# A change to a kernel

A Trainium2 kernel in Tile. Each change is traced through the code before it is run; then its result is given, and at the end why.

## The inputs

From the reference program:

~~~python
D_MODEL = 1024
BATCH = 1
SEQ = 1024
DEPTH = 1
N_META = 16
D_MIX = D_MODEL
D_ATTN = D_MIX // 2
D_CONV = D_MIX - D_ATTN
ATTN_HEADS = 4
HEAD_DIM = D_ATTN // (2 * ATTN_HEADS)
V_HEAD_DIM = 2 * HEAD_DIM
ROPE_DIM = HEAD_DIM // 4
ROPE_THETA = 500000.0
CONV_WIDTH = 31
D_FF = 4 * D_MODEL
Q_BLOCK = 128
EPS = 1e-6
N_Q_COLS = ATTN_HEADS * 2 * HEAD_DIM
N_K_COLS = ATTN_HEADS * 2 * HEAD_DIM
N_V_COLS = ATTN_HEADS * V_HEAD_DIM
N_C_COLS = 2 * D_CONV
D_IN = N_Q_COLS + N_K_COLS + N_V_COLS + N_C_COLS
kernel_name = "hymba_diffattn_conformer_hybrid"
_drawn_inputs = setup_inputs
def setup_inputs(seed: int = 0) -> dict:
    key = jax.random.key(seed)
    ks = jax.random.split(key, 20)
    f = jnp.float32
    n = lambda k, shape, s: (jax.random.normal(k, shape, f) * s).astype(f)
    return {
        "x": n(ks[0], (BATCH, SEQ, D_MODEL), 1.0),
        "meta_tokens": n(ks[1], (N_META, D_MODEL), 1.0),
        "norm1_gain": 1.0 + n(ks[2], (DEPTH, D_MODEL), 0.02),
        "w_in": n(ks[3], (DEPTH, D_MODEL, D_IN), D_MODEL ** -0.5),
        "q_norm_gain": 1.0 + n(ks[4], (DEPTH, HEAD_DIM), 0.02),
        "k_norm_gain": 1.0 + n(ks[5], (DEPTH, HEAD_DIM), 0.02),
        "lambda_q1": n(ks[6], (DEPTH, HEAD_DIM), 0.1),
        "lambda_k1": n(ks[7], (DEPTH, HEAD_DIM), 0.1),
        "lambda_q2": n(ks[8], (DEPTH, HEAD_DIM), 0.1),
        "lambda_k2": n(ks[9], (DEPTH, HEAD_DIM), 0.1),
        "subln_gain": 1.0 + n(ks[10], (DEPTH, V_HEAD_DIM), 0.02),
        "conv_w": n(ks[11], (DEPTH, CONV_WIDTH, D_CONV), CONV_WIDTH ** -0.5),
        "conv_b": n(ks[12], (DEPTH, D_CONV), 0.02),
        "conv_ln_gain": 1.0 + n(ks[13], (DEPTH, D_CONV), 0.02),
        "conv_ln_bias": n(ks[14], (DEPTH, D_CONV), 0.02),
        "w_out": n(ks[15], (DEPTH, D_MIX, D_MODEL), D_MIX ** -0.5),
        "norm2_gain": 1.0 + n(ks[16], (DEPTH, D_MODEL), 0.02),
        "w_up": n(ks[17], (DEPTH, D_MODEL, D_FF), D_MODEL ** -0.5),
        "w_down": n(ks[18], (DEPTH, D_FF, D_MODEL), D_FF ** -0.5),
    }
def setup_inputs(seed=0):
    import zlib
    import numpy as np
    out = dict(_drawn_inputs(seed))
    spreads = {}
    factors = {'norm1_gain': 2.851,
     'q_norm_gain': 6.126,
     'k_norm_gain': 5.251,
     'lambda_q1': 4.294,
     'lambda_k2': 8.0,
     'subln_gain': 5.054,
     'conv_b': 4.123,
     'conv_ln_gain': 6.486,
     'conv_ln_bias': 7.658,
     'norm2_gain': 3.51}
    for name, (base, spread) in spreads.items():
        noise = np.random.default_rng([zlib.crc32(name.encode()), seed]).standard_normal(out[name].shape)
        drawn = base * np.exp(spread * noise) if base else spread * noise
        out[name] = __import__('jax').numpy.asarray(drawn.astype(out[name].dtype))
    for name, factor in factors.items():
        out[name] = (out[name] * factor).astype(out[name].dtype)
    return out
~~~

## The kernel

This version passes the check below.

~~~python
import math
from contextlib import ExitStack
import concourse.bass as bass
import concourse.tile as tile
from concourse import mybir
from concourse.masks import make_identity
from concourse._compat import with_exitstack
F32 = mybir.dt.float32
F32R = mybir.dt.float32r
BF16 = mybir.dt.bfloat16
AF = mybir.ActivationFunctionType
ALU = mybir.AluOpType
AX = mybir.AxisListType
P = 128
D = 1024
NT = 8
NMETA = 16
NPOS = NMETA + NT * P
NH = 4
HD = 64
TAPS = 31
NF = 4096
EPS = 1e-6
NSLOT = 8
MASKED = -1e30
LATER = -200000
LOOK = 2
UQB = 3
FIN = 3
VPOS = 3
SPOS = (4, 6)
APOS = 1
CACT = [-5] * 4 + [-3] * 4
VBANK = "xsxxxxxxx"
C0 = 3
CS = 1.0
W0 = 18
AOUT = (19, 22, 23, 24, 28, 29, 30, 31)
KLAG = 1
KACT = False
YD = 4
LNA = (0, 1, 2, 3, 4, 5, 6, 7)
LNS = (0, 2)
CSP = 3
BLAG = 1
PRI = -150
WG = (True, True)
QG = False
WR = 2
@with_exitstack
def hybrid_layer_kernel(
    ctx: ExitStack,
    tc: tile.TileContext,
    x: bass.AP,
    meta: bass.AP,
    w_in: bass.AP,
    q_gain: bass.AP,
    k_gain: bass.AP,
    lams: bass.AP,
    cols: bass.AP,
    taps: bass.AP,
    rope: bass.AP,
    ngains: bass.AP,
    w_out: bass.AP,
    w_up: bass.AP,
    w_down: bass.AP,
    out: bass.AP,
):
    nc = tc.nc
    V, S, T, G = nc.vector, nc.scalar, nc.tensor, nc.gpsimd
    cp = ctx.enter_context(tc.tile_pool(name="cp", bufs=1))
    sp = ctx.enter_context(tc.tile_pool(name="sp", bufs=3))
    big = ctx.enter_context(tc.tile_pool(name="big", bufs=NSLOT))
    dr = ctx.enter_context(tc.tile_pool(name="dr", bufs=1, space=bass.MemoryType.DRAM))
    trp = ctx.enter_context(tc.tile_pool(name="trp", bufs=2, space=bass.MemoryType.PSUM))
    ps_a = tc.tile_pool(name="ps_a", bufs=6, space=bass.MemoryType.PSUM, reuse_waits="tile")
    pa = ps_a.__enter__()
    def slot(shape, dt, name):
        return big.tile(shape, dt, tag="slot", name=name)
    def tmp(shape, dt, name):
        return sp.tile(shape, dt, tag="tmp", name=name, bufs=4)
    def small(shape, name, bufs=2):
        return sp.tile(shape, F32, tag=name, name=name, bufs=bufs)
    def tr_bank(name):
        return trp.tile([P, 4, P], F32, tag="tr", name=name)
    RS = G
    warm = cp.tile([P, 1], F32, tag="warm", name="warm")
    G.memset(warm, 0.0)
    S.activation(warm, warm, AF.Exp)
    ident = cp.tile([P, P], F32, tag="ident", name="ident")
    make_identity(nc, ident)
    identb = cp.tile([P, P], BF16, tag="identb", name="identb")
    V.tensor_copy(identb, ident)
    maskb = cp.tile([P, P], BF16, tag="maskb", name="maskb")
    G.memset(maskb, 0.0)
    G.affine_select(out=maskb, in_=maskb, compare_op=ALU.is_ge, fill=MASKED, base=0,
                    pattern=[[-1, P]], channel_multiplier=1)
    mhalf = cp.tile([P, 8], F32, tag="mhalf", name="mhalf")
    G.memset(mhalf, -0.5)
    def rsqrt_of(dst, ss, eps):
        parts, n = ss.shape
        ms = small([P, 8], "ms", 4)[:parts, :n]
        RS.tensor_scalar(ms, ss, eps, None, ALU.add)
        G.tensor_tensor(out=dst, in0=ms, in1=mhalf[:parts, :n], op=ALU.pow)
    def split(hi, lo, src, eng=None):
        S.activation(hi, src, AF.Copy)
        (eng or V).tensor_tensor(out=lo, in0=src, in1=hi.bitcast(F32), op=ALU.subtract)
    def load_row(w, src, k, gain=None, eng=None):
        raw = sp.tile([P, 512], F32, tag="raw", name="raw", bufs=4)
        nc.sync.dma_start(raw, src[k * P:(k + 1) * P, :])
        if gain is None:
            split(w[:, 0, k, :], w[:, 1, k, :], raw, eng)
        else:
            g = gain[:, k:k + 1]
            S.activation(w[:, 0, k, :], raw, AF.Identity, scale=g)
            V.scalar_tensor_tensor(w[:, 1, k, :], raw, g, w[:, 0, k, :].bitcast(F32), ALU.mult, ALU.subtract)
    def load_half(src, name, gain=None, pool=None):
        w = (pool or wpool[0]).tile([P, 2, 4, 512], F32R, tag="slot", name=name)
        for k in range(4):
            load_row(w, src, k, gain)
        return w
    def load_in(g, pools=(None, None)):
        return [load_half(w_in[512 * hf:512 * hf + 512, 512 * g:512 * g + 512], f"w{g}{hf}",
                          gains[:, 0, 4 * hf:4 * hf + 4], pools[hf]) for hf in range(2)]
    wpool = [None]
    wp_a = tc.tile_pool(name="wp_a", bufs=2, reuse_waits="tile")
    wpool[0] = wp_a.__enter__()
    yt_pool = tc.tile_pool(name="yt_pool", bufs=1, side="right", reuse_waits="tile")
    ytp = yt_pool.__enter__()
    cv_pool = tc.tile_pool(name="cv_pool", bufs=1, side="right", reuse_waits="tile")
    cvp = cv_pool.__enter__()
    xm = cp.tile([P, 8, 48], F32R, tag="xm", name="xm")
    G.memset(xm.bitcast(F32), 0.0)
    mraw = slot([NMETA, D], F32, "mraw")
    nc.sync.dma_start(mraw, meta)
    xs = [slot([P, 4, D], F32, f"xs{g}") for g in range(2)]
    for t in range(2):
        nc.sync.dma_start(xs[0][:, t, :], x[t * P:(t + 1) * P, :])
    gains = cp.tile([P, 2, 8], F32, tag="gains", name="gains")
    nc.sync.dma_start(gains, ngains)
    xT = []
    for c in range(4):
        xT.append(slot([P, 2, 8, 260], F32R, f"xT{c}"))
    def xcol(t):
        return 4 + P * (t % 2)
    def norm_tile(src, parts, dst):
        ss = small([P, 1], "ss")
        junk = sp.tile([P, D], BF16, tag="tmp", name="junk", bufs=4)
        S.activation(junk[:parts, :], src, AF.Square, accum_out=ss[:parts])
        rs = small([P, 1], "rs")
        rsqrt_of(rs[:parts], ss[:parts], D * EPS)
        V.tensor_scalar(src, src, rs[:parts, 0:1], D ** 0.5, ALU.mult, ALU.mult)
        for hf in range(2):
            bank = tr_bank("xtr")
            for q in range(4):
                k = hf * 4 + q
                T.transpose(bank[:, q, :parts], src[:, k * P:(k + 1) * P], ident[:parts, :parts])
            dst(hf, bank)
    def meta_dst(hf, bank):
        ks = slice(4 * hf, 4 * hf + 4)
        split(xm[:, ks, 0:NMETA], xm[:, ks, 32:32 + NMETA], bank[:, :, :NMETA])
    norm_tile(mraw, NMETA, meta_dst)
    xmf = xm.bitcast(F32)
    for c in range(4):
        for part in range(2):
            o = 32 * part + 4 * c
            V.tensor_copy(xT[c][:, part, :, 0:4], xmf[:, :, o:o + 4])
    def x_tile(t):
        def tok_dst(hf, bank):
            c0 = xcol(t)
            split(xT[t // 2][:, 0, 4 * hf:4 * hf + 4, c0:c0 + P],
                  xT[t // 2][:, 1, 4 * hf:4 * hf + 4, c0:c0 + P], bank)
        norm_tile(xs[t // 4][:, t % 4, :], P, tok_dst)
    x_tile(0)
    x_tile(1)
    wu = [load_in(3)]
    for t in range(2, 8):
        nc.sync.dma_start(xs[t // 4][:, t % 4, :], x[t * P:(t + 1) * P, :])
    for t in range(2, 8):
        x_tile(t)
    cvec = cp.tile([P, 4, 4], F32, tag="cvec", name="cvec")
    nc.sync.dma_start(cvec, cols)
    cw = cvp.tile([P, 4, TAPS], F32, tag="cw", name="cw")
    nc.sync.dma_start(cw, taps)
    V.tensor_scalar(cw, cw, 0.5, None, ALU.mult)
    lnh = cp.tile([P, 2, 4], F32, tag="lnh", name="lnh")
    V.tensor_scalar(lnh[:, 0, :], cvec[:, :, 1], 0.5, None, ALU.mult)
    V.tensor_scalar(lnh[:, 1, :], cvec[:, :, 2], 0.5, None, ALU.mult)
    gsub = cp.tile([P, 1], F32, tag="gsub", name="gsub")
    V.tensor_scalar(gsub, cvec[:, 0, 3:4], (1.0 - 0.2) * P ** 0.5, None, ALU.mult)
    gq = tmp([P, HD], F32, "gq")
    gk = tmp([P, HD], F32, "gk")
    nc.sync.dma_start(gq, q_gain.partition_broadcast(P))
    nc.sync.dma_start(gk, k_gain.partition_broadcast(P))
    rtab = tmp([P, 9, 2, 8], F32, "rtab")
    nc.sync.dma_start(rtab, rope)
    tab_pool = tc.tile_pool(name="tab_pool", bufs=1, side="right", reuse_waits="tile")
    tbp = tab_pool.__enter__()
    qtab = tbp.tile([P, 9, 2, 16], F32, tag="qtab", name="qtab")
    ktab = tbp.tile([P, 9, 2, 16], F32, tag="ktab", name="ktab")
    for tab, g in ((qtab, gq), (ktab, gk)):
        for half in range(2):
            gh = g[:, 8 * half:8 * half + 8].unsqueeze(1).broadcast_to([P, 9, 8])
            V.tensor_tensor(out=tab[:, :, 0, 8 * half:8 * half + 8], in0=rtab[:, :, 0, :], in1=gh, op=ALU.mult)
            V.tensor_tensor(out=tab[:, :, 1, 8 * half:8 * half + 8], in0=rtab[:, :, 1, :], in1=gh, op=ALU.mult)
        V.tensor_scalar(tab[:, :, 1, 8:16], tab[:, :, 1, 8:16], -1.0, None, ALU.mult)
    V.tensor_scalar(qtab, qtab, HD ** 0.5, None, ALU.mult)
    gqk = cp.tile([P, HD], F32, tag="gqk", name="gqk")
    V.memset(gqk, 1.0)
    V.tensor_tensor(out=gqk[:, 16:], in0=gq[:, 16:], in1=gk[:, 16:], op=ALU.mult)
    V.tensor_scalar(gqk[:, 16:], gqk[:, 16:], HD ** 0.5, None, ALU.mult)
    lraw = tmp([P, 4, HD], F32, "lraw")
    nc.sync.dma_start(lraw, lams.partition_broadcast(P))
    lpr = tmp([P, 2, HD], F32, "lpr")
    V.tensor_tensor(out=lpr, in0=lraw[:, 0:2, :], in1=lraw[:, 2:4, :], op=ALU.mult)
    lsum = cp.tile([P, 2], F32, tag="lsum", name="lsum")
    V.tensor_reduce(lsum, lpr, axis=AX.X, op=ALU.add)
    lexp = cp.tile([P, 2], F32, tag="lexp", name="lexp")
    S.activation(lexp, lsum, AF.Exp)
    nlam = cp.tile([P, 1], F32, tag="nlam", name="nlam")
    V.tensor_tensor(out=nlam, in0=lexp[:, 1:2], in1=lexp[:, 0:1], op=ALU.subtract)
    V.tensor_scalar(nlam, nlam, -(0.8 - 0.6 * math.exp(-0.3 * 0)), None, ALU.add)
    NK = NPOS // 2
    KO = NMETA // 2
    csum = cvp.tile([P, 4, 15], F32, tag="csum", name="csum")
    V.tensor_tensor(out=csum, in0=cw[:, :, 30:1:-2], in1=cw[:, :, 29::-2], op=ALU.add)
    cb2 = cvp.tile([P, 4], F32, tag="cb2", name="cb2")
    V.tensor_scalar(cb2, cvec[:, :, 0], 2.0, None, ALU.mult)
    yt = ytp.tile([P, 4, NPOS], F32, tag="yt", name="yt")
    def fir(dst, src, k0, tap, n, bias, ka, kb):
        if bias is None:
            S.activation(dst[:, ka - k0:kb - k0], src[:, ka:kb], AF.Copy, scale=tap(0))
        else:
            S.activation(dst[:, ka - k0:kb - k0], src[:, ka:kb], AF.Identity, bias=bias, scale=tap(0))
        for d in range(1, n):
            lo = max(ka, d)
            o = dst[:, lo - k0:kb - k0]
            V.scalar_tensor_tensor(o, src[:, lo - d:kb - d], tap(d), o, ALU.mult, ALU.add)
    cab = {}
    def conv_taps(j, ka, kb, which):
        hb = yt[:, j, :].rearrange("p (s k) -> p s k", s=2)
        def even(d):
            return cw[:, j, TAPS - 1 - 2 * d:TAPS - 2 * d]
        def odd(d):
            return cw[:, j, TAPS - 2 - 2 * d:TAPS - 1 - 2 * d]
        def both(d):
            return csum[:, j, d:d + 1] if d < 15 else even(d)
        with tc.high_priority(offset=LATER):
            if ka == 0:
                cab[j] = [cvp.tile([P, NK - KO + o], F32, tag=n, name=n) for n, o in (("ca", 0), ("cb", 1), ("cc", 0))]
            ca, cb, cc = cab[j]
            if "a" in which:
                fir(ca, hb[:, 0, :], KO, even, 16, cvec[:, j, 0:1], max(ka, KO), kb)
            if "b" in which:
                fir(cb, hb[:, 1, :], KO - 1, odd, 15, None, max(ka, KO - 1), kb)
            if "c" in which:
                xs_ = cvp.tile([P, NK], F32, tag="cx", name="cx")
                V.tensor_tensor(out=xs_, in0=hb[:, 0, :], in1=hb[:, 1, :], op=ALU.add)
                fir(cc, xs_, KO, both, 16, cb2[:, j:j + 1], KO, NK)
                y = yt[:, j, 0:D].rearrange("p (k s) -> p k s", s=2)
                V.tensor_tensor(out=y[:, :, 0], in0=ca, in1=cb[:, 0:NK - KO], op=ALU.add)
                V.tensor_tensor(out=cc, in0=cc, in1=ca, op=ALU.subtract)
                V.tensor_tensor(out=y[:, :, 1], in0=cc, in1=cb[:, 1:], op=ALU.subtract)
    def three(ps, st, mv, first, last):
        T.matmul(ps, st[0], mv[0], start=first, stop=False)
        T.matmul(ps, st[0], mv[1], start=False, stop=False)
        T.matmul(ps, st[1], mv[0], start=False, stop=last)
    for jp in range(2):
        if jp == 0:
            wu.append(load_in(4, (big, big)))
            wk_ = load_in(1, (big, None))
        w = wu[jp]
        order = [(0, 0), (0, 1)] if jp == 0 else []
        order += [(c, jj) for jj in range(2) for c in range(4) if (c, jj) not in order]
        for c, jj in order:
            pu = []
            for ag in range(2):
                ps = pa.tile([P, 512], F32, tag="mm", name="pu")[:, :260]
                f0 = 256 * jj + P * ag
                for k in range(8):
                    wk = w[k // 4]
                    three(ps, (wk[:, 0, k % 4, f0:f0 + P], wk[:, 1, k % 4, f0:f0 + P]),
                          (xT[c][:, 0, k, :], xT[c][:, 1, k, :]), k == 0, k == 7)
                pu.append(ps)
            th = tmp([P, 260], F32, "th")
            S.activation(th, pu[1], AF.Tanh, scale=0.5)
            for n0, n1, k0 in ((4, 260, KO + P * c), (0, 4, 2 * c)):
                dst = yt[:, 2 * jp + jj, :].rearrange("p (s k) -> p k s", s=2)[:, k0:k0 + (n1 - n0) // 2, :]
                V.scalar_tensor_tensor(dst, th[:, n0:n1].rearrange("p (k s) -> p k s", s=2), 1.0,
                                       pu[0][:, n0:n1].rearrange("p (k s) -> p k s", s=2), ALU.add, ALU.mult)
            j = 2 * jp + jj
            if c == 3:
                conv_taps(j, 0, NK, "abc")
    def proj(w, t, bank=None):
        if bank is None:
            bank = pa.tile([P, 512], F32, tag="mm", name="pq")
        if t is None:
            for k in range(8):
                wk = w[k // 4]
                for part in range(2):
                    T.matmul(bank[:48, :], xm[:, k, :], wk[:, part, k % 4, :],
                             start=k == 0 and part == 0, stop=k == 7 and part == 1)
            both = tmp([P, 512], F32, "pm")[:NMETA, :]
            S.activation(both, bank[32:32 + NMETA, :], AF.Copy)
            V.tensor_tensor(out=both, in0=both, in1=bank[:NMETA, :], op=ALU.add)
            return both
        for k in range(8):
            c0 = xcol(t)
            st = (xT[t // 2][:, 0, k, c0:c0 + P], xT[t // 2][:, 1, k, c0:c0 + P])
            wk = w[k // 4]
            three(bank, st, (wk[:, 0, k % 4, :], wk[:, 1, k % 4, :]), k == 0, k == 7)
        return bank
    def sumsq(ps, n):
        ss = small([P, 8], "ss8")
        for g in range(8):
            junk = sp.tile([P, HD], BF16, tag="junk", name="junk3", bufs=2)
            S.activation(junk[:n], ps[:, g * HD:(g + 1) * HD], AF.Square, accum_out=ss[:n, g:g + 1])
        return ss
    def rope_inplace(v, tab, tt, n):
        m1 = tmp([P, 2, 8, 2, 8], F32, "rot")
        V.tensor_tensor(out=m1[:n].rearrange("p a g h d -> p a g (h d)"),
                        in0=v[:, :, 0:16].unsqueeze(1).broadcast_to([n, 2, 8, 16]),
                        in1=tab[:n, tt].unsqueeze(2).broadcast_to([n, 2, 8, 16]), op=ALU.mult)
        V.tensor_tensor(out=v[:, :, 0:16].rearrange("p g (h d) -> p g h d", h=2),
                        in0=m1[:n, 0], in1=m1[:n, 1, :, ::-1, :], op=ALU.add)
    kst = [slot([P, 4, NPOS], F32R, f"kst{hp}") for hp in range(2)]
    kpend = []
    kn_pool = tc.tile_pool(name="kn_pool", bufs=2, side="right", reuse_waits="tile")
    knp = kn_pool.__enter__()
    def k_front(tt):
        n = NMETA if tt == 0 else P
        ps = proj(wk_, None if tt == 0 else tt - 1)
        ss = sumsq(ps, n)
        rk = small([P, 8], "rk")
        rsqrt_of(rk[:n], ss[:n], HD * EPS)
        kn = knp.tile([P, 512], F32, tag="kn", name="kn", bufs=KLAG + 1)[:n]
        kv = kn.rearrange("p (g d) -> p g d", d=HD)
        if KACT:
            for g in range(8):
                S.activation(kv[:, g, :], ps[:, g * HD:(g + 1) * HD], AF.Identity, scale=rk[:n, g:g + 1])
        else:
            V.tensor_tensor(out=kv, in0=ps.rearrange("p (g d) -> p g d", d=HD),
                            in1=rk[:n].unsqueeze(2).broadcast_to([n, 8, HD]), op=ALU.mult)
        rope_inplace(kv, ktab, tt, n)
        return tt, kn
    def k_back(tt, kn):
        n = NMETA if tt == 0 else P
        c0 = 0 if tt == 0 else NMETA + P * (tt - 1)
        for hp in range(2):
            kt = knp.tile([P, 2, 4, HD], F32R, tag="kt", name="kt", bufs=2)[:n]
            src = kn.rearrange("p (a h c d) -> p a h c d", a=2, h=2, c=2)[:, hp]
            split(kt[:, :, 0::3, :], kt[:, :, 1:3, :], src)
            bank = tr_bank("ktr")
            ktf = kt.bitcast(F32).rearrange("p h b d -> p (h b d)")
            for q in range(4):
                T.transpose(bank[:, q, :n], ktf[:, q * P:(q + 1) * P], ident[:n, :n])
            S.activation(kst[hp][:, :, c0:c0 + n], bank[:, :, :n], AF.Copy)
    for tt in range(9 + KLAG):
        if tt < 9:
            kpend.append(k_front(tt))
        if tt >= KLAG:
            k_back(*kpend.pop(0))
    kn_pool.__exit__(None, None, None)
    wq_ = load_in(0, (None, big))
    qs = slot([P, NT, 512], F32, "qs")
    r8 = cp.tile([P, NT, 8], F32, tag="r8", name="r8")
    for t in range(NT):
        ps = proj(wq_, t)
        ss = sumsq(ps, P)
        rsqrt_of(r8[:, t, :], ss, HD * EPS)
        qv = qs[:, t, :].rearrange("p (g d) -> p g d", d=HD)
        V.tensor_tensor(out=qv, in0=ps.rearrange("p (g d) -> p g d", d=HD),
                        in1=gqk.unsqueeze(1).broadcast_to([P, 8, HD]), op=ALU.mult)
        V.tensor_tensor(out=qv[:, :, 0:1], in0=qv[:, :, 0:1], in1=qv[:, :, 0:1], op=ALU.max)
        rope_inplace(qv, qtab, t + 1, P)
    wv_ = load_in(2)
    vs, mc = [], []
    ps_a.__exit__(None, None, None)
    tab_pool.__exit__(None, None, None)
    cv_pool.__exit__(None, None, None)
    ps_b = tc.tile_pool(name="ps_b", bufs=2, space=bass.MemoryType.PSUM, reuse_waits="tile")
    pb = ps_b.__enter__()
    st_pool = tc.tile_pool(name="st_pool", bufs=1, side="right", reuse_waits="tile")
    stp = st_pool.__enter__()
    def xbank(name):
        return pb.tile([P, 4, P], F32, tag="x", name=name, bufs=2).rearrange("p a b -> p (a b)")
    def vbank(t):
        if VBANK[t] == "x":
            return xbank("pv")
        return pb.tile([P, 1024], F32, tag="s", name="pv")[:, :512]
    state = {}
    def conv_norm(t):
        cs = slice(t * P, (t + 1) * P)
        if t in LNS:
            bank = pb.tile([P, 8, P], F32, tag="s", name="ctrs")[:, 0:4, :]
        else:
            bank = tr_bank("ctr")
        for j in range(4):
            T.transpose(bank[:, j, :], yt[:, j, cs], ident)
        flat = bank.rearrange("p a b -> p (a b)")
        st6 = small([P, 6], "st6")
        V.bn_stats(st6, flat)
        mv = small([P, 2], "mv")
        V.bn_aggr(mv, st6)
        rs = small([P, 1], "rs")
        rsqrt_of(rs, mv[:, 1:2], EPS)
        if t in LNA:
            nm = small([P, 1], "nm")
            V.scalar_tensor_tensor(nm, mv[:, 0:1], -1.0, rs, ALU.mult, ALU.mult)
            S.activation(yt[:, :, cs], bank, AF.Identity, bias=nm[:, 0:1], scale=rs[:, 0:1])
        else:
            V.tensor_scalar(yt[:, :, cs], bank, mv[:, 0:1], rs[:, 0:1], ALU.subtract, ALU.mult)
    def conv_act(hf, j):
        if j == 0:
            mc.append(slot([P, 2, 4, 512], F32R, f"mc{hf}"))
        bank = tr_bank("ctr2")
        for q in range(4):
            t = 4 * hf + q
            T.transpose(bank[:, q, :], yt[:, j, t * P:(t + 1) * P], ident)
        flat = bank.rearrange("p a b -> p (a b)")
        y = tmp([P, 512], F32, "y")
        if j < YD:
            V.tensor_scalar(y, flat, lnh[:, 0, j:j + 1], lnh[:, 1, j:j + 1], ALU.mult, ALU.add)
        else:
            S.activation(y, flat, AF.Identity, bias=lnh[:, 1, j:j + 1], scale=lnh[:, 0, j:j + 1])
        th = tmp([P, 512], F32, "th2")
        S.activation(th, y, AF.Tanh)
        V.scalar_tensor_tensor(y, th, 1.0, y, ALU.add, ALU.mult)
        split(mc[hf][:, 0, j, :], mc[hf][:, 1, j, :], y)
    ma = [None, None]
    l0s = small([P, NT, NH], "l0s", bufs=1)
    def qstack(i, h, pool=None):
        qt = sp.tile([P, 384], F32R, tag="raw", name="qt", bufs=4)
        qsrc = qs[:, i, h * P:(h + 1) * P].rearrange("p (c d) -> p c d", c=2)
        qt_dup = qt[:, 0:256].rearrange("p (c b d) -> p c b d", c=2, b=2)
        qt_lo = qt[:, 256:384].rearrange("p (c d) -> p c d", c=2)
        S.activation(qt_dup, qsrc.unsqueeze(2).broadcast_to([P, 2, 2, HD]), AF.Copy)
        (G if QG else V).tensor_tensor(out=qt_lo, in0=qsrc, in1=qt_dup[:, :, 0, :].bitcast(F32), op=ALU.subtract)
        qtf = qt.bitcast(F32)
        bank = pb.tile([P, 4, P], F32, tag="x", name="qtr", bufs=2)
        for q in range(3):
            T.transpose(bank[:, q, :], qtf[:, q * P:(q + 1) * P], ident)
        uq = pool.tile([P, 3, P], F32R, tag=f"uq{h}", name=f"uq{h}") if pool else ap.tile([P, 3, P], F32R, tag="uq", name="uq", bufs=UQB)
        S.activation(uq, bank[:, 0:3, :], AF.Copy)
        return uq, bank
    def scores(i, h, uq, bank, pool=None):
        nkeys = NMETA + P * (i + 1)
        n = 4 * (7 - i) + h
        if n < 2:
            pt = pool.tile([P, 2, NPOS], F32, tag=f"pt{n}", name=f"pt{n}")
        elif n % 3 == 2:
            pt = ap.tile([P, 2, NPOS], F32, tag="pt", name="pt", bufs=1)
        else:
            pt = late_pools["pt"].tile([P, 2, NPOS], F32, tag="pt", name="pt", bufs=2)
        l1 = small([P, 1], "l1", 4)
        lead = NMETA if nkeys > 1024 else 0
        nmain = nkeys - lead
        def score(ps, c, k0, k1):
            kt = kst[h // 2][:, 2 * (h % 2) + c, :]
            rows = slice(64 * c, 64 * c + 64)
            diag = k1 == nkeys
            T.matmul(ps, uq[:, c, :], kt[:, k0:k1], start=True, stop=False)
            T.matmul(ps, uq[rows, 2, :], kt[rows, k0:k1], start=False, stop=not diag)
            if diag:
                T.matmul(ps[:, k1 - k0 - P:k1 - k0], identb, maskb, start=False, stop=True)
        for c in range(2):
            g = 2 * h + c
            lsum_ = l0s[:, i, h:h + 1] if c == 0 else l1
            if lead:
                msp = bank[:, 3, lead * c:lead * c + lead]
                score(msp, c, 0, lead)
                msb = small([P, NMETA], "msb", 4)
                V.tensor_copy(msb, msp)
                mxm = small([P, 1], "mxm", 4)
                V.tensor_reduce(mxm, msb, axis=AX.X, op=ALU.max)
            sps = pb.tile([P, 1024], F32, tag="s", name="sps")
            if nmain <= 512:
                base = 0
                score(sps[:, 0:nmain], c, lead, nkeys)
            else:
                hfw = nmain // 2
                base = 512 - hfw
                score(sps[:, base:512], c, lead, lead + hfw)
                score(sps[:, 512:512 + hfw], c, lead + hfw, nkeys)
            smain = sps[:, base:base + nmain]
            mx = small([P, 1], "mx", 4)
            bias = small([P, 1], "bias", 4)
            V.tensor_reduce(mx, smain, axis=AX.X, op=ALU.max)
            if lead:
                V.tensor_tensor(out=mx, in0=mx, in1=mxm, op=ALU.max)
            V.scalar_tensor_tensor(bias, mx, -1.0, r8[:, i, g:g + 1], ALU.mult, ALU.mult)
            S.activation(pt[:, c, lead:nkeys], smain, AF.Exp, bias=bias[:, 0:1], scale=r8[:, i, g:g + 1],
                         accum_out=lsum_)
            if lead:
                le = small([P, 1], "le")
                S.activation(pt[:, c, 0:lead], msb, AF.Exp, bias=bias[:, 0:1], scale=r8[:, i, g:g + 1],
                             accum_out=le)
                V.tensor_tensor(out=lsum_, in0=lsum_, in1=le, op=ALU.add)
        return pt, l1
    def mix(i, h, pt, l1):
        nkeys = NMETA + P * (i + 1)
        rc = small([P, 1], "rc")
        V.reciprocal(rc, l1)
        V.scalar_tensor_tensor(rc, l0s[:, i, h:h + 1], nlam[:, 0:1], rc, ALU.mult, ALU.mult)
        a = pt[:, 0, 0:nkeys]
        V.scalar_tensor_tensor(a, pt[:, 1, 0:nkeys], rc[:, 0:1], a, ALU.mult, ALU.add)
        u = ap.tile([P, 2, 9, P], F32R, tag="u", name="u")
        groups = [[0]] + [list(range(b, min(b + 4, i + 2))) for b in range(1, i + 2, 4)]
        for grp in groups:
            bank = tr_bank("atr")
            n = NMETA if grp[0] == 0 else P
            for q, b in enumerate(grp):
                k0 = NMETA + P * (b - 1) if b else 0
                T.transpose(bank[:n, q, :], a[:, k0:k0 + n], ident)
            b0, b1 = grp[0], grp[-1] + 1
            split(u[:n, 0, b0:b1, :], u[:n, 1, b0:b1, :], bank[:n, :b1 - b0, :])
        return u
    def values(i, h, u):
        if h == 0:
            state["osb"] = tmp([P, NH, P], F32, "osb")
            state["oss"] = small([P, NH], "oss")
        osb, oss = state["osb"], state["oss"]
        ops = pb.tile([P, 4, P], F32, tag="x", name="ops", bufs=2).rearrange("p a b -> p (a b)")[:, :256]
        for b in range(i + 2):
            n = P if b else NMETA
            vb = (vs[(b - 1) // 4][:, (b - 1) % 4] if b else vm)[:, h]
            T.matmul(ops, u[:n, 0, b, :], vb.rearrange("p a e -> p (a e)"), start=b == 0, stop=False)
            T.matmul(ops[:, 0:P], u[:n, 1, b, :], vb[:, 0, :], start=False, stop=b == i + 1)
        ob = ap.tile([P, P], F32, tag="ob", name="ob")
        S.activation(ob, ops[:, P:2 * P], AF.Copy)
        V.tensor_tensor(out=osb[:, h, :], in0=ops[:, 0:P], in1=ob, op=ALU.add)
        S.activation(ob, osb[:, h, :], AF.Square, accum_out=oss[:, h:h + 1])
    def finish(i, osb, oss):
        if i % 4 == 3:
            ma[i // 4] = (aux if i == 7 else big).tile([P, 2, NH, 512], F32R, tag="slot", name=f"ma{i // 4}")
        r0 = small([P, NH], "r0")
        V.reciprocal(r0, l0s[:, i, :])
        V.tensor_tensor(out=oss, in0=oss, in1=r0, op=ALU.mult)
        V.tensor_tensor(out=oss, in0=oss, in1=r0, op=ALU.mult)
        sr = small([P, NH], "sr")
        rsqrt_of(sr, oss, P * EPS)
        V.tensor_tensor(out=sr, in0=sr, in1=r0, op=ALU.mult)
        V.tensor_tensor(out=osb, in0=osb, in1=sr.unsqueeze(2).broadcast_to([P, NH, P]), op=ALU.mult)
        bank = tr_bank("otr")
        for h in range(NH):
            T.transpose(bank[:, h, :], osb[:, h, :], ident)
        mt = ma[i // 4]
        cs = slice((i % 4) * P, (i % 4) * P + P)
        S.activation(mt[:, 0, :, cs], bank, AF.Identity, scale=gsub[:, 0:1])
        V.scalar_tensor_tensor(mt[:, 1, :, cs], bank, gsub[:, 0:1], mt[:, 0, :, cs].bitcast(F32),
                               ALU.mult, ALU.subtract)
    def wout(e, nh, rows):
        if 0 in rows:
            pool = big
            state[e, nh] = pool.tile([P, 2, 4, 512], F32R, tag="slot", name=f"wo{e}{nh}")
        for k in rows:
            load_row(state[e, nh], w_out[512 * e:512 * e + 512, 512 * nh:512 * nh + 512], k,
                     eng=G if WG[e] else None)
    def half_out(pool, m, w, t):
        if pool is pb:
            ps = pb.tile([P, 4, P], F32, tag="x", name="po", bufs=2).rearrange("p a b -> p (a b)")
        else:
            ps = pool.tile([P, 512], F32, tag="mm", name="po")
        cs = slice((t % 4) * P, (t % 4) * P + P)
        src = m[t // 4]
        for e in range(4):
            three(ps, (src[:, 0, e, cs], src[:, 1, e, cs]), (w[:, 0, e, :], w[:, 1, e, :]), e == 0, e == 3)
        return ps
    cvo = {}
    def conv_out(t, nh):
        if t == NT - 1:
            wout(1, nh, range(4))
        ps = half_out(pb, mc, state[1, nh], t)
        xr = sp.tile([P, 512], F32, tag="raw", name="xr", bufs=4)
        nc.sync.dma_start(xr, x[t * P:(t + 1) * P, 512 * nh:512 * nh + 512])
        st = tmp([P, 512], F32, "cvo")
        V.tensor_tensor(out=st, in0=xr, in1=ps, op=ALU.add)
        cvo[t, nh] = dr.tile([P, 512], F32, tag=f"cvo{t}{nh}", name=f"cvo{t}{nh}")
        nc.sync.dma_start(cvo[t, nh], st)
    h2 = [None, None]
    def attn_out(pool, t, nh):
        if t % 4 == 3 and nh == 0:
            h2[t // 4] = big.tile([P, 4, D], F32, tag="slot", name=f"h2{t // 4}")
        hs = h2[t // 4][:, t % 4, 512 * nh:512 * nh + 512]
        nc.sync.dma_start(hs, cvo[t, nh])
        ps = half_out(pool, ma, state[0, nh], t)
        V.tensor_tensor(out=hs, in0=hs, in1=ps, op=ALU.add)
    uqs, pend = [], []
    for t in range(NT):
        ps = proj(wv_, t, vbank(t))
        if t % 4 == 0:
            vs.append(slot([P, 4, NH, 2, P], F32R, f"vs{t // 4}"))
        dst = vs[t // 4][:, t % 4]
        pv = ps.rearrange("p (h e) -> p h e", h=NH)
        split(dst[:, :, 0, :], dst[:, :, 1, :], pv)
        if t == VPOS:
            for tt in range(NT):
                conv_norm(tt)
        for h in range(2):
            if t == SPOS[h]:
                uqs.append(qstack(7, h, stp))
                pend.append(scores(7, h, *uqs.pop(0), stp))
        for k in range(8):
            if CACT[k] == t - 10:
                conv_act(k // 4, k % 4)
    psm = proj(wv_, None, vbank(NT))
    wp_a.__exit__(None, None, None)
    at_pool = tc.tile_pool(name="at_pool", bufs=2, reuse_waits="tile")
    ap = at_pool.__enter__()
    vm = ap.tile([NMETA, NH, 2, P], F32R, tag="vm", name="vm", bufs=1)
    split(vm[:, :, 0, :], vm[:, :, 1, :], psm.rearrange("p (h e) -> p h e", h=NH))
    units = [(i, h) for i in reversed(range(NT)) for h in range(NH)]
    fill_at = {}
    for k, (t, nh) in enumerate([(t, nh) for nh in range(2) for t in reversed(range(NT))]):
        fill_at.setdefault(C0 + int(k * CS), []).append((conv_out, t, nh))
    for k in range(8):
        fill_at.setdefault(W0 + k // WR, []).append((wout, 0, k // 4, [k % 4]))
    for k, n in enumerate(AOUT):
        fill_at.setdefault(n, []).append((attn_out, pb, 7 - k // 2, k % 2))
    mixed, done, aux = [], [], None
    late_pools = {}
    def ahead(n):
        for m in [n + LOOK + 1] if n else [2, 3]:
            if m < len(units):
                uqs.append(qstack(*units[m]))
        if n + LOOK < len(units):
            pend.append(scores(*units[n + LOOK], *uqs.pop(0)))
    for h in range(2):
        if SPOS[h] >= NT:
            uqs.append(qstack(7, h, stp))
            pend.append(scores(7, h, *uqs.pop(0), stp))
    for n in range(len(units) + BLAG):
        if n != 1:
            ahead(n)
        for k in range(8):
            if CACT[k] == n or n == 0 and -2 <= CACT[k] < 0:
                conv_act(k // 4, k % 4)
        if n < len(units):
            mixed.append(mix(*units[n], *pend.pop(0)))
        if n == 1:
            st_pool.__exit__(None, None, None)
            yt_pool.__exit__(None, None, None)
            aux = ctx.enter_context(tc.tile_pool(name="aux", bufs=1, side="right", reuse_waits="tile"))
            ap2 = tc.tile_pool(name="ap2", bufs=2, reuse_waits="tile")
            late_pools["pt"] = ap2.__enter__()
            ahead(1)
        if n >= BLAG:
            i, h = units[n - BLAG]
            values(i, h, mixed.pop(0))
            if h == NH - 1:
                done.append((n + FIN, i, state["osb"], state["oss"]))
            if done and (n >= done[0][0] or n - BLAG == len(units) - 1):
                finish(*done.pop(0)[1:])
        with tc.high_priority(offset=PRI):
            for f, *a in fill_at.get(n, []):
                f(*a)
    ap2.__exit__(None, None, None)
    at_pool.__exit__(None, None, None)
    ps_b.__exit__(None, None, None)
    wpool[0] = ctx.enter_context(tc.tile_pool(name="wp_b", bufs=3, reuse_waits="tile"))
    pcm = ctx.enter_context(tc.tile_pool(name="ps_c", bufs=6, space=bass.MemoryType.PSUM, reuse_waits="tile"))
    hn = [None, None]
    def norm2(t):
        hv = h2[t // 4][:, t % 4, :]
        cs = slice((t % 4) * P, (t % 4) * P + P)
        if t % 4 == 3:
            hn[t // 4] = [slot([P, 2, 4, 512], F32R, f"hn{t // 4}{kf}") for kf in range(2)]
        ss = small([P, 1], "ss")
        junk = sp.tile([P, D], BF16, tag="tmp", name="junk2", bufs=4)
        S.activation(junk, hv, AF.Square, accum_out=ss)
        rs = small([P, 1], "rs")
        rsqrt_of(rs, ss, D * EPS)
        for kf in range(2):
            xn = tmp([P, 512], F32, "xn")
            V.tensor_scalar(xn, hv[:, 512 * kf:512 * kf + 512], rs[:, 0:1], D ** 0.5, ALU.mult, ALU.mult)
            bank = tr_bank("htr")
            for q in range(4):
                T.transpose(bank[:, q, :], xn[:, q * P:(q + 1) * P], ident)
            dst = hn[t // 4][kf]
            split(dst[:, 0, :, cs], dst[:, 1, :, cs], bank)
    late = [(7 - k // 2, k % 2) for k in range(len(AOUT), 16)]
    for t in (7, 6, 5, 4):
        norm2(t)
        for _ in range(2):
            if late and t < 7:
                attn_out(pcm, *late.pop(0))
    for a in late:
        attn_out(pcm, *a)
    for t in (3, 2, 1, 0):
        norm2(t)
    NB = NF // 512
    def load_up(b):
        return [load_half(w_up[512 * hf:512 * hf + 512, 512 * b:512 * b + 512], f"wup{hf}",
                          gains[:, 1, 4 * hf:4 * hf + 4]) for hf in range(2)]
    def load_down(b):
        return [load_half(w_down[512 * b:512 * b + 512, 512 * nh:512 * nh + 512], f"wdn{nh}",
                          pool=big) for nh in range(2)]
    wup = load_up(0)
    wdn = load_down(0)
    for b in range(NB):
        at = [None, None]
        for c in (1, 0):
            dst = (wpool[0] if c else aux).tile([P, 2, 4, 512], F32R, tag="slot", name=f"at{c}")
            at[c] = dst
            for f in range(4):
                ps = pcm.tile([P, 512], F32, tag="mm", name="pf")
                for k in range(8):
                    w = wup[k // 4]
                    mv = hn[c][k // 4]
                    three(ps, (w[:, 0, k % 4, f * P:(f + 1) * P], w[:, 1, k % 4, f * P:(f + 1) * P]),
                          (mv[:, 0, k % 4, :], mv[:, 1, k % 4, :]), k == 0, k == 7)
                r = tmp([P, 512], F32, "r")
                S.activation(r, ps, AF.Relu)
                V.tensor_tensor(out=r, in0=r, in1=r, op=ALU.mult)
                split(dst[:, 0, f, :], dst[:, 1, f, :], r)
        if b + 1 < NB:
            wup = load_up(b + 1)
        nwdn = load_down(b + 1) if b + 1 < NB else None
        for t in reversed(range(NT)):
            hv = h2[t // 4][:, t % 4, :]
            src = at[t // 4]
            cs = slice((t % 4) * P, (t % 4) * P + P)
            for nh in range(2):
                ps = pcm.tile([P, 512], F32, tag="mm", name="pd")
                for f in range(4):
                    three(ps, (src[:, 0, f, cs], src[:, 1, f, cs]), (wdn[nh][:, 0, f, :], wdn[nh][:, 1, f, :]),
                          f == 0, f == 3)
                hs = hv[:, 512 * nh:512 * nh + 512]
                V.tensor_tensor(out=hs, in0=hs, in1=ps, op=ALU.add)
                if b == NB - 1:
                    nc.sync.dma_start(out[t * P:(t + 1) * P, 512 * nh:512 * nh + 512], hs)
        wdn = nwdn
def kernel(**inputs):
    import numpy as np
    import concourse.bacc as bacc
    from concourse.bass_utils import run_bass_kernel_spmd
    f = {k: np.asarray(v) for k, v in inputs.items()}
    w_in = f["w_in"][0]
    pos = np.arange(NPOS, dtype=np.float32)
    inv = np.float32(500000.0) ** (-np.arange(0, 16, 2, dtype=np.float32) / np.float32(16))
    ang = pos[:, None] * inv[None, :].astype(np.float32)
    tab = np.stack([np.cos(ang), np.sin(ang)], axis=1).astype(np.float32)
    rope = np.zeros((P, 9, 2, 8), np.float32)
    rope[:NMETA, 0] = tab[:NMETA]
    rope[:, 1:] = tab[NMETA:].reshape(NT, P, 2, 8).transpose(1, 0, 2, 3)
    wu = w_in[:, 1536:].reshape(D, 2, 4, P).transpose(0, 2, 1, 3).reshape(D, 1024)
    w_all = np.concatenate([w_in[:, :1536], wu], axis=1)
    ngains = np.stack([f["norm1_gain"][0].reshape(8, P).T, f["norm2_gain"][0].reshape(8, P).T], axis=1)
    cols = np.zeros((P, 4, 4), np.float32)
    for n, name in enumerate(("conv_b", "conv_ln_gain", "conv_ln_bias")):
        cols[:, :, n] = f[name][0].reshape(4, P).T
    cols[:, 0, 3] = f["subln_gain"][0]
    taps = f["conv_w"][0].reshape(TAPS, 4, P).transpose(2, 1, 0)
    arrs = [
        ("x", f["x"][0]),
        ("meta", f["meta_tokens"]),
        ("w_in", w_all),
        ("q_gain", f["q_norm_gain"][0]),
        ("k_gain", f["k_norm_gain"][0]),
        ("lams", np.stack([f["lambda_q1"][0], f["lambda_q2"][0], f["lambda_k1"][0], f["lambda_k2"][0]])),
        ("cols", cols),
        ("taps", taps),
        ("rope", rope),
        ("ngains", ngains),
        ("w_out", f["w_out"][0]),
        ("w_up", f["w_up"][0]),
        ("w_down", f["w_down"][0]),
    ]
    nc = bacc.Bacc("TRN2", target_bir_lowering=False, num_devices=1, dynamic_dma_scratch_size=512)
    arrays, args = {}, []
    for name, a in arrs:
        a = np.ascontiguousarray(a)
        arrays[f"in_{name}"] = a
        args.append(nc.dram_tensor(f"in_{name}", a.shape, mybir.dt.from_np(a.dtype), kind="ExternalInput").ap())
    args.append(nc.dram_tensor("out_0", (NT * P, D), F32, kind="ExternalOutput").ap())
    with tile.TileContext(nc, schedule_with_timeline_sim=True) as tc:
        hybrid_layer_kernel(tc, *args)
    r = run_bass_kernel_spmd(nc, [arrays], core_ids=[0])
    return r.results[0]["out_0"].reshape(1, NT * P, D)
~~~

## The check

Each version is built for the chip and then run in the instruction-level simulator with its race detector on. The run must end, and the outputs must be finite and agree with the reference within bounds. A version can fail by a data race, a semaphore race, a deadlock, NaN or inf, wrong values, a read of memory that it has not written, or a refusal by the build. The simulator fills memory that was never written with NaN and refuses most reads of bytes that still belong to an earlier tile. Tile gives a tile its slot at its first write; tiles of one tag take their slots in the order in which the code first writes them, while other ready work may be reordered; a deadlock over slots is found when the kernel is built. The race detector takes semaphore waits and drains, with what follows from them, as order. Queue order serves between TensorE's matmuls and transposes, except in the row-tile case below; on another engine it does not order a compute instruction's write after an earlier compute instruction's read, whatever the distance. It also counts as data races, when nothing orders them, two engines on one PSUM bank and 32-partition quadrant, reads included; two matmuls from different row tiles of one tiling mode into one bank and quadrant; and two Pool instructions in which different Q7 cores both read or both write the same 16 partitions, the cores being counted from each operand's start partition. A wait on an engine's compute instruction covers its earlier compute instructions. Most reads of SBUF or PSUM bytes last written under another tensor's name are refused, padding included.

## Change 1, to the kernel above

~~~diff
--- before.py
+++ after.py
@@ -27,26 +27,36 @@
 LOOK = 2
 UQB = 3
 FIN = 3
-VPOS = 3
+VPOS = (3, 4)
+APOSN = (3, 6)
 SPOS = (4, 6)
-APOS = 1
-CACT = [-5] * 4 + [-3] * 4
 VBANK = "xsxxxxxxx"
-C0 = 3
+C0 = -1
 CS = 1.0
-W0 = 18
-AOUT = (19, 22, 23, 24, 28, 29, 30, 31)
+W0 = 12
+AOUT = (16, 18, 20, 22, 24, 26, 28, 30)
 KLAG = 1
 KACT = False
-YD = 4
+YD = (0, 4)
 LNA = (0, 1, 2, 3, 4, 5, 6, 7)
 LNS = (0, 2)
 CSP = 3
 BLAG = 1
 PRI = -150
 WG = (True, True)
-QG = False
+QG = -1
+QDI = 3
+QD = 'V'
+SQ = -1
+SQR = "G"
+MM = True
 WR = 2
+CORD = (0, 1, 2, 3, 4, 5, 6, 7)
+W1 = -1
+W1T = 5
+W11 = -1
+WR1 = 1
+W1P = 0
 @with_exitstack
 def hybrid_layer_kernel(
     ctx: ExitStack,
@@ -419,7 +429,7 @@
             T.transpose(bank[:, q, :], yt[:, j, t * P:(t + 1) * P], ident)
         flat = bank.rearrange("p a b -> p (a b)")
         y = tmp([P, 512], F32, "y")
-        if j < YD:
+        if j < YD[hf]:
             V.tensor_scalar(y, flat, lnh[:, 0, j:j + 1], lnh[:, 1, j:j + 1], ALU.mult, ALU.add)
         else:
             S.activation(y, flat, AF.Identity, bias=lnh[:, 1, j:j + 1], scale=lnh[:, 0, j:j + 1])
@@ -434,8 +444,12 @@
         qsrc = qs[:, i, h * P:(h + 1) * P].rearrange("p (c d) -> p c d", c=2)
         qt_dup = qt[:, 0:256].rearrange("p (c b d) -> p c b d", c=2, b=2)
         qt_lo = qt[:, 256:384].rearrange("p (c d) -> p c d", c=2)
-        S.activation(qt_dup, qsrc.unsqueeze(2).broadcast_to([P, 2, 2, HD]), AF.Copy)
-        (G if QG else V).tensor_tensor(out=qt_lo, in0=qsrc, in1=qt_dup[:, :, 0, :].bitcast(F32), op=ALU.subtract)
+        qdup = qsrc.unsqueeze(2).broadcast_to([P, 2, 2, HD])
+        if i > QDI:
+            S.activation(qt_dup, qdup, AF.Copy)
+        else:
+            (G if QD == "G" else V).tensor_copy(qt_dup, qdup)
+        (G if i <= QG else V).tensor_tensor(out=qt_lo, in0=qsrc, in1=qt_dup[:, :, 0, :].bitcast(F32), op=ALU.subtract)
         qtf = qt.bitcast(F32)
         bank = pb.tile([P, 4, P], F32, tag="x", name="qtr", bufs=2)
         for q in range(3):
@@ -463,6 +477,19 @@
             T.matmul(ps, uq[rows, 2, :], kt[rows, k0:k1], start=False, stop=not diag)
             if diag:
                 T.matmul(ps[:, k1 - k0 - P:k1 - k0], identb, maskb, start=False, stop=True)
+        if nkeys <= 512 and MM:
+            sps = pb.tile([P, 2, 512], F32, tag="s", name="sps")[:, :, :nkeys]
+            for c in range(2):
+                score(sps[:, c, :], c, 0, nkeys)
+            mx = small([P, 2], "mx2", 4)
+            V.tensor_reduce(mx, sps, axis=AX.X, op=ALU.max)
+            bias = small([P, 2], "bias2", 4)
+            V.scalar_tensor_tensor(bias, mx, -1.0, r8[:, i, 2 * h:2 * h + 2], ALU.mult, ALU.mult)
+            for c in range(2):
+                S.activation(pt[:, c, 0:nkeys], sps[:, c, :], AF.Exp, bias=bias[:, c:c + 1],
+                             scale=r8[:, i, 2 * h + c:2 * h + c + 1],
+                             accum_out=l0s[:, i, h:h + 1] if c == 0 else l1)
+            return pt, l1
         for c in range(2):
             g = 2 * h + c
             lsum_ = l0s[:, i, h:h + 1] if c == 0 else l1
@@ -505,10 +532,11 @@
         a = pt[:, 0, 0:nkeys]
         V.scalar_tensor_tensor(a, pt[:, 1, 0:nkeys], rc[:, 0:1], a, ALU.mult, ALU.add)
         u = ap.tile([P, 2, 9, P], F32R, tag="u", name="u")
-        groups = [[0]] + [list(range(b, min(b + 4, i + 2))) for b in range(1, i + 2, 4)]
-        for grp in groups:
+        merged = (i + 2) % 4 != 1
+        groups = [list(range(b, min(b + 4, i + 2))) for b in range(0 if merged else 1, i + 2, 4)]
+        for grp in groups if merged else [[0]] + groups:
             bank = tr_bank("atr")
-            n = NMETA if grp[0] == 0 else P
+            n = P if merged or grp[0] else NMETA
             for q, b in enumerate(grp):
                 k0 = NMETA + P * (b - 1) if b else 0
                 T.transpose(bank[:n, q, :], a[:, k0:k0 + n], ident)
@@ -529,10 +557,15 @@
         ob = ap.tile([P, P], F32, tag="ob", name="ob")
         S.activation(ob, ops[:, P:2 * P], AF.Copy)
         V.tensor_tensor(out=osb[:, h, :], in0=ops[:, 0:P], in1=ob, op=ALU.add)
-        S.activation(ob, osb[:, h, :], AF.Square, accum_out=oss[:, h:h + 1])
+        if i > SQ:
+            S.activation(ob, osb[:, h, :], AF.Square, accum_out=oss[:, h:h + 1])
+        elif h == NH - 1:
+            sq = tmp([P, NH, P], F32, "sq")
+            G.tensor_tensor(out=sq, in0=osb, in1=osb, op=ALU.mult)
+            (G if SQR == "G" else V).tensor_reduce(oss, sq, axis=AX.X, op=ALU.add)
     def finish(i, osb, oss):
         if i % 4 == 3:
-            ma[i // 4] = (aux if i == 7 else big).tile([P, 2, NH, 512], F32R, tag="slot", name=f"ma{i // 4}")
+            ma[i // 4] = (aux if i == 7 and W11 < 0 else big).tile([P, 2, NH, 512], F32R, tag="slot", name=f"ma{i // 4}")
         r0 = small([P, NH], "r0")
         V.reciprocal(r0, l0s[:, i, :])
         V.tensor_tensor(out=oss, in0=oss, in1=r0, op=ALU.mult)
@@ -551,7 +584,7 @@
                                ALU.mult, ALU.subtract)
     def wout(e, nh, rows):
         if 0 in rows:
-            pool = big
+            pool = aux if e == 1 and nh == 1 and W11 >= 0 else big
             state[e, nh] = pool.tile([P, 2, 4, 512], F32R, tag="slot", name=f"wo{e}{nh}")
         for k in rows:
             load_row(state[e, nh], w_out[512 * e:512 * e + 512, 512 * nh:512 * nh + 512], k,
@@ -568,7 +601,7 @@
         return ps
     cvo = {}
     def conv_out(t, nh):
-        if t == NT - 1:
+        if t == CORD[0] and (1, nh) not in state:
             wout(1, nh, range(4))
         ps = half_out(pb, mc, state[1, nh], t)
         xr = sp.tile([P, 512], F32, tag="raw", name="xr", bufs=4)
@@ -593,16 +626,20 @@
         dst = vs[t // 4][:, t % 4]
         pv = ps.rearrange("p (h e) -> p h e", h=NH)
         split(dst[:, :, 0, :], dst[:, :, 1, :], pv)
-        if t == VPOS:
-            for tt in range(NT):
-                conv_norm(tt)
+        if t == W1T:
+            with tc.high_priority(offset=W1P):
+                wout(1, 0, range(4))
+        for hf in range(2):
+            if t == VPOS[hf]:
+                for tt in range(4 * hf, 4 * hf + 4):
+                    conv_norm(tt)
+            if t == APOSN[hf]:
+                for j in range(4):
+                    conv_act(hf, j)
         for h in range(2):
             if t == SPOS[h]:
                 uqs.append(qstack(7, h, stp))
                 pend.append(scores(7, h, *uqs.pop(0), stp))
-        for k in range(8):
-            if CACT[k] == t - 10:
-                conv_act(k // 4, k % 4)
     psm = proj(wv_, None, vbank(NT))
     wp_a.__exit__(None, None, None)
     at_pool = tc.tile_pool(name="at_pool", bufs=2, reuse_waits="tile")
@@ -611,8 +648,11 @@
     split(vm[:, :, 0, :], vm[:, :, 1, :], psm.rearrange("p (h e) -> p h e", h=NH))
     units = [(i, h) for i in reversed(range(NT)) for h in range(NH)]
     fill_at = {}
-    for k, (t, nh) in enumerate([(t, nh) for nh in range(2) for t in reversed(range(NT))]):
+    for k, (t, nh) in enumerate([(t, nh) for nh in range(2) for t in CORD]):
         fill_at.setdefault(C0 + int(k * CS), []).append((conv_out, t, nh))
+    if W11 >= 0:
+        for k in range(4):
+            fill_at.setdefault(W11 + k // WR1, []).insert(0, (wout, 1, 1, [k]))
     for k in range(8):
         fill_at.setdefault(W0 + k // WR, []).append((wout, 0, k // 4, [k % 4]))
     for k, n in enumerate(AOUT):
@@ -629,12 +669,20 @@
         if SPOS[h] >= NT:
             uqs.append(qstack(7, h, stp))
             pend.append(scores(7, h, *uqs.pop(0), stp))
-    for n in range(len(units) + BLAG):
+    for n in range(-1, len(units) + BLAG):
+        if n < 0:
+            with tc.high_priority(offset=PRI):
+                for f, *a in fill_at.get(n, []):
+                    f(*a)
+            continue
+        if n == W1:
+            with tc.high_priority(offset=W1P):
+                wout(1, 0, range(4))
         if n != 1:
             ahead(n)
-        for k in range(8):
-            if CACT[k] == n or n == 0 and -2 <= CACT[k] < 0:
-                conv_act(k // 4, k % 4)
+        if n == 0 and APOSN[1] >= NT:
+            for j in range(4):
+                conv_act(1, j)
         if n < len(units):
             mixed.append(mix(*units[n], *pend.pop(0)))
         if n == 1:
~~~

### Trace

1. Hunks in order.
- Constants: `VPOS`, `APOSN` and `YD` become pairs; `C0=-1`, `W0=12`, new `AOUT`; `CACT` and `APOS` go. `SQ=-1`, `QG=-1`, `W1=-1` and `W11=-1` are switches.
- `conv_act`: `YD[hf]` picks VectorE or ScalarE.
- `qstack`: for `i <= 3` `qt_dup` is copied by VectorE.
- `scores`: a merged path for `nkeys <= 512`; one "s" tile, new tags "mx2" and "bias2".
- `mix`: block 0 joins the next transposes, except for i = 3 and 7.
- `values`, `finish`, `wout`: branches on `SQ` and `W11`.
- `conv_out`: loads weights only when `(1, nh)` is absent.
- V loop: `wout(1, 0)` at t=5, norms at t=3 and 4, `conv_act` at t=3 and 6.
- `fill_at` and main loop: order `CORD`, a trip n=-1.

2. Names. Does anything still read `CACT`, or index a plain integer? Both `CACT` loops are deleted; `VPOS[hf]`, `APOSN[hf]` and `YD[hf]` all index pairs. `aux` in `wout` sits behind `e == 1 and nh == 1 and W11 >= 0`; for (1,1) `W11 >= 0` is false and the name is not picked. `wout` is defined before the V loop. With `SQ=-1`, `i > SQ` always holds, so the ScalarE square still fills `oss`. `W1=-1` is never met: n=-1 reaches `continue` first.

3. Slots of `big` (8). Entering the V loop, live are xT0..3, kst0, kst1, qs and vs0 (wq_'s half is released by the q projections).
- t=3: mc0 takes xT0's slot; xT0's last reader is `proj` at t=1.
- t=4: vs1 takes xT1's; last read at t=3.
- t=5: wo10 takes xT2's; `proj(wv_, 5)` is emitted before `wout`.
- t=6: mc1 needs a slot. Live: xT3, two kst, qs, vs0, vs1, mc0, wo10, which is eight. xT3 is read by `proj` at t=7, emitted later.

4. Does mc1's wait close a cycle? `proj` at t=7 needs xT3, wv_ and an "x" bank. The preceding "x" users are proj 6 and `qstack(7, 1, stp)`. Proj 6's bank is drained by `split` into vs1, already slotted. The qstack bank is released once `scores(7,1)` has done `V.tensor_copy(msb, msp)`; that needs qt from "raw", "s" banks and stp tiles. The four raw tiles before qt are wo10's, and wo10 has xT2's slot after proj 5. The stalled `conv_act(1, ..)` can hold the "tmp" tiles and "tr" banks; neither is used by `proj` at t=7, `qstack` or `scores`. So proj 7 is ready work and may go ahead, xT3 is released, and mc1 gets its slot. mc1 is the next in order of its tag, with no other "slot" tile queued before it that needs it. No cycle.

5. mc0 before vs1 at t=3/4: vs1's first write must follow mc0's, which waits for the late FIR work through yt. FIR reads cw, csum and yt, and nothing of the V projection; a wait, not a loop.

6. Slots in the main loop. `conv_out(t,0)` falls at n=-1..6, `conv_out(t,1)` at n=7..14. n=7: `(1,1)` is absent, so wo11 needs a slot; all eight are kst0, kst1, qs, vs0, vs1, mc0, mc1, wo10, and wo10's last reader is `conv_out(7,0)` at n=6. n=12: wo00 needs mc0's slot; its last reader `conv_out(3,1)` is at n=10. n=14: wo01 comes after `conv_out(7,1)` in the same list, which frees mc1 and wo11. n=16: h2_1 takes the other. ma0 (i=3) is created at n=23; vs1's last reader is `values(4,3)` at n=16. After the loop kst0, kst1, qs and vs0 leave four of the five slots that hn and h2_0 need; the fifth comes from wo00, wo01 or ma0 after the last `attn_out`.

7. Is `attn_out` issued before its data? finish(7), (6), (5), (4) fall at n=7, 11, 15, 19; `attn_out` for t=7, 6, 5, 4 at n=16/18, 20/22, 24/26, 28/30. wo00 is complete at n=13, wo01 at n=15. `cvo[7,0]` and `cvo[7,1]` come at n=6 and 14. At n=-1 `conv_out(0,0)` reads mc0 columns 0..127, written by `conv_act(0, j)` for all four j; mc1 is first read at n=3.

8. `conv_act(0)` at t=3 reads yt tiles 0..3. `conv_norm` writes `yt[:, :, cs]` per tile, so tiles 0..3 are normalised by the loop just above it; 4..7 at t=4, before t=6. The ScalarE Identity form takes `lnh` columns as per-partition pointers, which is legal from PSUM to SBUF.

9. Merged `mix`. i=6: 8 blocks, groups 0..3 and 4..7. i=4: 6 blocks, [0..3],[4,5]. i=0: [0,1]. i=3 and 7: 5 and 9 blocks, [0] then fours, n=16 for [0]. Does block 0 with n=128 read unwritten bytes? `k0=0`, `a[:, 0:128]`, and nkeys is at least 144. Rows 16..127 of `u[:, :, 0]` duplicate block 1's keys; would they be counted twice? `values` keeps `n = P if b else NMETA`, so only rows 0..15 enter. Last block i=6: k0 = 16+128·6 = 784, end 912 = nkeys.

10. Merged `scores`: i ≤ 2, nkeys 400, 272, 144. The tile is 4096 bytes, c=0 in its first bank and c=1 in the second, so each `start=True` clears another bank: the Trainium skill's PSUM page gives the zero region as one 2 KiB bank. The K=64 matmuls of c=0 and c=1, on different rows, also hit different banks. The mask lands at columns nkeys-128..nkeys. `tensor_reduce` over X gives [P,2], one maximum per c. ScalarE waits for `bias`, which depends on that reduce, so the two engines do not meet in the bank. Both l0s and l1 are written. n is at least 20 here, so pt comes from ap or ap2, both open.

11. `V.tensor_copy(qt_dup, qdup)`: SBUF to SBUF, fp32 to F32R, same form as `V.tensor_copy(xT[c]...)`, here on values not yet rounded. If the copy rounds like ScalarE's, qt_lo holds the rest; the Trainium skill does not say how VectorE rounds F32R. Even rounding of q alone would be a small relative error in these scores. The subtract that follows is a tracked dependency.

12. Space, bytes per partition at the tightest point, before st_pool leaves. cp 3424; sp 8192+8192+256+1792 = 18432, plus the new 256 = 18688; big 8·16640 = 133120; yt 16640; stp 2·1536+2·8320 = 19712; at_pool 4096+8320+4608+18432+1024 = 36480. Sum 228064. The Trainium skill's SBUF page gives 224 KiB = 229376; with the declared 512-byte DMA scratch 228864 remain, 800 above the sum. It fits, if that scratch size is all that is reserved. The kn_pool phase is 224192.

13. Weighing. The riskiest new access is mc1's first write at t=6, with all eight slots taken; it is closed by `proj(wv_, 7)` needing nothing that the stalled `conv_act` holds. Next are the small spare space and the VectorE rounding. No line shows a fault; a pass is forecast.

Verdict before the run: it passes the check (chance of passing: 80 in 100).

### Result

The version passed the check.

## Why change 1 passed

A near version deadlocked:

~~~text
DeadlockException: Deadlock detected!
Tile qt_2995 (needed by I-2996, InstActivation from kernel.py::442) is waiting for a slot of tag 'raw' of pool 'sp' (bufs=4); all of that tag's slots are held by raw_2915, raw_2919, raw_2923, raw_2927.
Tile wo10_2914 (needed by I-2917, InstActivation from kernel.py::111) is waiting for a slot of tag 'slot' of pool 'big' (bufs=8); all of that tag's slots are held by kst0_1562, kst1_1563, mc0_2837, qs_2218, vs0_2689, vs1_2911, xT2_110, xT3_111.
Tile th2_3146 (needed by I-3147, InstActivation from kernel.py::432) is waiting for a slot of tag 'tmp' of pool 'sp' (bufs=4); all of that tag's slots are held by y_3108, y_3120, y_3132, y_3144.
[cut]
~~~

From that version to this one (the hunks that bear on the fault; 5 others are left out):

~~~diff
--- before.py
+++ after.py
@@ -45,9 +45,14 @@
 PRI = -150
 WG = (True, True)
-QG = False
+QG = -1
+QDI = 3
+QD = 'V'
+SQ = -1
+SQR = "G"
+MM = True
 WR = 2
 CORD = (0, 1, 2, 3, 4, 5, 6, 7)
 W1 = -1
-W1T = 4
+W1T = 5
 W11 = -1
 WR1 = 1
~~~

The weak place is the slot of `wo10`. All eight "slot" tiles of `big` are taken when its turn comes, so it must inherit `xT2`'s, whose last reader is `proj(wv_, 5, ...)`. `W1T = 5` puts `wout(1, 0, range(4))` after that projection, and after `qstack(7, 0, stp)` of t=4, which therefore takes its "raw" tile first.

The near version has `W1T = 4`. In that trip `wout` stands before `qstack`. The message shows `wo10_2914` waiting while `xT2_110` and `xT3_111` hold slots, and `qt_2995` waiting while `raw_2915`, `raw_2919`, `raw_2923` and `raw_2927`, the four rows loaded for `wo10`, hold all of "raw". The closing link is likely the "x" banks, since the message is cut: proj 5's bank comes after `qtr`, which needs `qt`; tiles of a tag are first written in code order. So `wo10` waits for `xT2`, `xT2` for proj 5, proj 5 for `qtr`, `qt` for "raw", "raw" for `wo10`. `th2_3146` is likely a consequence: its four `y` tiles await `mc1`, next behind `wo10`. The rule comes from the check's slot-order statement and the message.

The later `qstack(7, 1, stp)` at t=6 follows proj 5, so its "raw" wait ends.

The trace in hindsight. Step 3 decided it, with step 4. Step 3 gave the slot order and noted that `proj(wv_, 5)` precedes `wout`; the holders in the message agree with its list. Step 4 followed raw, "x" and `wo10` to the end.

Recounted: step 12's 228064 bytes and 224192 bytes, the trips of steps 6 and 7, the `nkeys` values of step 10. 

The pass settles that the sum of step 12 fits and, for these inputs, the `tensor_copy` rounding left open in step 11, which rested on no stated rule. What either does on a chip is not run.

To carry over. When a weight load is moved earlier into a full slot pool, find the last reader of the tile whose slot it inherits, and check that nothing that reader needs (here a PSUM bank queued behind a `qt`) waits for staging tiles that the load already holds.
